# A change to a kernel

A Trainium2 kernel in raw Bass. Each change is traced through the code before it is run; then its result is given, and at the end why.

## The inputs

From the reference program:

~~~python
D_MODEL = 1024
BATCH = 1
SEQ = 256
DEPTH = 1
HEAD_DIM = 64
FOX_HEADS = 8
DIFF_HEADS = 4
FOX_WIDTH = FOX_HEADS * HEAD_DIM
DIFF_WIDTH = DIFF_HEADS * 2 * HEAD_DIM
MIX_WIDTH = FOX_WIDTH + DIFF_WIDTH
IN_WIDTH = 3 * FOX_WIDTH + FOX_HEADS + 3 * DIFF_WIDTH
D_FF = ((8 * D_MODEL // 3 + 255) // 256) * 256
BLOCK_Q = 128
EPS = 1e-6
PLE_DIM = 256
SGU_CHUNK = 128
SGU_GROUPS = 8
SGU_WIDTH = D_MODEL
SGU_GROUP_DIM = SGU_WIDTH // SGU_GROUPS
ATT_HEADS = 16
ATT_WIDTH = ATT_HEADS * HEAD_DIM
MOBA_BLOCK = 256
MOBA_TOPK = 3
Q_CHUNK = 64
REL_BUCKETS = 32
REL_MAX_DIST = 1024
D_FF_2 = 4 * D_MODEL
SPLITS = (SGU_WIDTH, SGU_WIDTH, ATT_WIDTH, ATT_WIDTH, ATT_WIDTH, D_MODEL, D_MODEL)
IN_COLS = sum(SPLITS)
_gather_blocks = jax.vmap(jax.vmap(lambda blocks, idx: blocks[idx]))
_drawn_inputs = setup_inputs
def setup_inputs(seed=0):
    out = dict(first_inputs(seed))
    for name, value in second_inputs(seed + 1).items():
        if name != "x":
            out[name + "_2"] = value
    return out
def setup_inputs(seed=0):
    import zlib
    import numpy as np
    out = dict(_drawn_inputs(seed))
    spreads = {}
    factors = {'ln1_g': 8.0,
     'ln2_g': 8.0,
     'b_f': 8.0,
     'fox_qk_g': 8.0,
     'diff_qk_g': 8.0,
     'diff_lam': 3.128,
     'diff_norm_g': 25.732,
     'ln_v_g_2': 41.912,
     'ln_v_b_2': 64.0,
     'norm_ple_g_2': 200.0,
     'norm_mix_g_2': 8.0,
     'b_sgu_spatial_2': 8.0,
     'rel_bias_2': 27.093,
     'norm_ffn_g_2': 8.0,
     'p_2': 8.0,
     'w_ple_gate_2': 8.0,
     'w_ple_proj_2': 8.0}
    for name, (base, spread) in spreads.items():
        noise = np.random.default_rng([zlib.crc32(name.encode()), seed]).standard_normal(out[name].shape)
        drawn = base * np.exp(spread * noise) if base else spread * noise
        out[name] = __import__('jax').numpy.asarray(drawn.astype(out[name].dtype))
    for name, factor in factors.items():
        out[name] = (out[name] * factor).astype(out[name].dtype)
    return out
~~~

## The kernel

This version passes the check below. Parts that the changes do not touch are left out, as marked.

~~~python
from contextlib import ExitStack
from math import exp as _exp
import numpy as np
import concourse.bass as bass
from concourse import mybir
F32 = mybir.dt.float32
F32R = mybir.dt.float32r
ALU = mybir.AluOpType
ACT = mybir.ActivationFunctionType
AX = mybir.AxisListType.X
P = 128
D = 1024
S = 256
TB = S // P
KC = D // P
HD = 64
FOX, DIFF, MOBA = 8, 4, 16
GATE = HD + FOX
W = 512
DFF = 2816
DFF2 = 4096
EPS = 1e-6
MASKED = -1e30
BUCKETS = 32
LAM_INIT = 0.8 - 0.6 * _exp(0.0)
SKEW = 384
RAW, SPL = 5, 3
STAGE = 19820
C_ID, C_MASK, C_ALIBI, C_HOT = 0, 128, 384, 1408
C_ALL = C_HOT + SKEW
V_LN1, V_B1, V_LN2, V_MIX, V_FFN, V_PLE, V_BS, V_QK, V_DN = 0, 8, 24, 32, 40, 48, 56, 64, 68
V_ALL = 69
V_EARLY = V_LN2
V_C = V_ALL + 3
PAIRS = FOX // 2 + DIFF + MOBA // 2
FOX_P, DIFF_P = FOX // 2, DIFF
BETWEEN = {"fox": (2, 0, 1, 1, 1), 3: (1, 0, 1, 1, 1), "diff": (1, 0, 1, 0, 1), 7: (1, 0, 0, 0, 1),
           "moba": (2, 0, 1, 0, 1), 8: (2, 0, 1, 0, 0), 15: (2, 1, 1, 0, 1)}
def kind_of(u):
    return "fox" if u < FOX_P else "diff" if u < FOX_P + DIFF_P else "moba"
def plan():
    tiles, slabs, order = [], [], []
    def tile(name, n, chunks, operand, width=W):
        tiles.append(dict(name=name, n=n, K=chunks, operand=operand, width=width))
        return len(tiles) - 1
    def slab(T, weight, col, k0, chunks=4, width=W):
        s = len(slabs)
        slabs.append(dict(weight=weight, row=k0 * P, chunks=chunks, col=col, cols=width))
        return [("piece", dict(T=T, k=k0 + j, slab=s, off=j * width, first=j == 0, last=j == chunks - 1))
                for j in range(chunks)]
    def whole(name, n, weight, col, operand, width=W):
        T = tile(name, n, KC, operand, width)
        return slab(T, weight, col, 0, 4, width) + slab(T, weight, col, 4, 4, width) + [("evac", T)]
    def long(name, n, weight, operand, chunks):
        T = tile(name, n, chunks, operand)
        out = []
        for k0 in range(0, chunks, 4):
            out += slab(T, weight, n * W, k0, min(4, chunks - k0))
        return out + [("evac", T)]
    def halves(name, weight, col, operand, ahead, between, after=()):
        Ts = [tile(name, n, KC, operand) for n in range(2)]
        out = slab(Ts[0], weight, col, 0) + ahead + slab(Ts[1], weight, col + W, 0) + between
        for n, T in enumerate(Ts):
            out += slab(T, weight, col + n * W, 4) + [("evac", T)] + (after[n] if after else [])
        return out
    def insert(items, *at):
        out = list(items)
        for pos, steps in sorted(at, reverse=True, key=lambda x: x[0]):
            out[pos:pos] = steps
        return out
    def attention(us, filler, late=()):
        filler = list(filler)
        def fill(n):
            out = []
            while n > 0 and filler:
                it = filler.pop(0)
                out.append(it)
                n -= it[0] in ("piece", "ada")
            while filler and filler[0][0] not in ("piece", "ada"):
                out.append(filler.pop(0))
            return out
        out = []
        for u in us:
            moba, c = kind_of(u) == "moba", BETWEEN.get(u, BETWEEN[kind_of(u)])
            out += [("probs", u)]
            if u != us[-1]:
                out += [("scores", u + 1)]
            if moba and u != us[0]:
                out += [("back", u - 1)]
            out += fill(c[0]) + [("probsT", (u, 0))] + ([("probsT", (u, 1))] if moba else [])
            if u != us[-1]:
                out += [("exp", u + 1)]
            out += fill(c[1])
            if u + 2 <= us[-1]:
                out += [("heads", u + 2)]
            out += fill(c[2])
            if kind_of(u) == "fox":
                out += [("probsT", (u, 1))] + fill(c[3])
            out += [("values", u)] + fill(c[4])
            if u == FOX_P + 2:
                out += [("diffnorm", 0)]
            if u == FOX_P + 3:
                out += [("diffnorm", 1)] + turns("diff", 0, (0,))
        late = filler + list(late)
        if moba:
            out += late[:3] + [("back", us[-1])]
            late = late[3:]
        return out + late
    def turns(kind, n, pairs):
        return [("turn", (kind, n, h)) for h in pairs]
    def parts(kind, n, pairs):
        return [("part", (kind, n, h)) for h in pairs]
    ada = [("ada", j) for j in range(3 * KC)]
    fox = [tile("fox", n, KC, "h") for n in range(3)]
    def rows(j):
        return [("chunk", j), ("rows", j)]
    early = [("split", None)]
    order += [("cond", 0), ("chunk", 0), ("sums0", 0), ("norm", 0), ("rows", 0), ("early", 0), ("xT", 0), ("col", 0), *early,
              ("part0", 0)]
    for j in range(KC):
        slabs.append(dict(weight="w_in", row=j * P, chunks=1, col=0, cols=3 * W))
        step = [("piece", dict(T=fox[n], k=j, slab=j, off=n * W, first=n == 0, last=n == 2)) for n in range(3)]
        if j < KC - 1:
            order += rows(j + 1) + step[:1] + [("xT", j + 1), ("col", j + 1), *early, ("part0", j + 1)]
            order += step[1:]
            order += {KC - 3: [("setup", 0)], KC - 2: [("relbias", 0)]}.get(j, [])
        else:
            order += step[:1] + [("evac", fox[0])] + early + step[1:2] + [("evac", fox[1]), ("vectors", 0)]
            order += step[2:] + [("evac", fox[2])]
    order += early + [("lam", 0), ("fgate", 0), ("unit", 0), ("logf", 0), ("unit", 1)]
    tail = []
    for n in range(3):
        tail += whole("diff", n, "w_in", 3 * W + FOX + n * W, "h")
    tail = insert(tail, (4, early), (6, [("heads", 0)]), (9, early + [("scores", 0), ("heads", 1), ("exp", 0)]),
                  (11, [("unit", 2)]), (20, [("unit", 3)]), *[(20 + j, [ada[8 + j]]) for j in range(6)])
    wo = [tile("w_out", n, KC, "mix") for n in range(2)]
    fill = slab(wo[0], "w_out", 0, 0) + slab(wo[1], "w_out", W, 0)
    tail += insert(fill, *[(2 * j, [ada[14 + j]] + ([("grow", 0)] if j == 2 else [])) for j in range(4)])
    ahead = tail.index(("unit", 2))
    order += tail[:ahead]
    tail = tail[ahead:]
    order += attention(list(range(FOX_P + DIFF_P)), tail, ada[18:20])
    order += ada[20:22] + turns("diff", 0, (1,)) + insert(slab(wo[0], "w_out", 0, 4), (2, [("mod", 1)])) + [("evac", wo[0])]
    order += insert(slab(wo[1], "w_out", W, 4), (1, [("sums", (1, 0))])) + [("evac", wo[1]), ("sums", (1, 1))] + ada[22:24]
    order += [("norm", 1), ("first", 0), ("mod", 2), ("first", 1)]
    order += turns("norm", 1, (0, 1)) + parts("norm", 1, (0, 1)) + [("first", 2), ("first", 3)]
    order += turns("norm", 1, (2, 3)) + [("split", None)] + parts("norm", 1, (2, 3))
    late = []
    for n in range((DFF + W - 1) // W):
        width = min(W, DFF - n * W)
        now = whole("gate", n, "w_gate", n * W, "h", width) + whole("up", n, "w_up", n * W, "h", width)
        order += insert(now, (4, late))
        late = turns("hid", n, range(width // 256))
    order += insert(long("down", 0, "w_down", "hid", DFF // P), (4, late), (8, [("grow", 1)]))
    order += insert(long("down", 1, "w_down", "hid", DFF // P), (6, [("sums", (2, 0)), *turns("norm", 2, (0, 1))]))
    order += [("sums", (2, 1)), ("norm", 2)]
    order += halves("v", "w_in_2", D, "h", turns("norm", 2, (2, 3)), [], [[("spatial", 0)], []])
    order += [("layernorm", 0)]
    for n in (0, 1):
        order += whole("u", n, "w_in_2", n * W, "h")
    for j, name in enumerate(("q", "k", "vatt")):
        for n in (0, 1):
            now = whole(name, n, "w_in_2", 2 * D + j * D + n * W, "h")
            if (j, n) == (2, 1):
                m = FOX_P + DIFF_P
                now = insert(now, (0, [("heads", m)]), (3, [("scores", m), ("heads", m + 1), ("exp", m)]))
            order += now
            if (j, n) == (0, 1):
                order += [("sgu", 0), ("sgu", 1)]
    gates = []
    for n in (0, 1):
        for j, name in enumerate(("ga", "gb")):
            gates += whole(name, n, "w_in_2", 5 * D + j * D + n * W, "h")
    wo = [tile("w_out2", n, KC, "h") for n in range(2)]
    gates = insert(gates, (len(gates) - 7, [("merge", 0)]), (len(gates) - 5, turns("merge", 0, (0, 1))))
    most = slab(wo[0], "w_out_2", 0, 0) + slab(wo[1], "w_out_2", W, 0)
    order += attention(list(range(FOX_P + DIFF_P, PAIRS)), gates, most[:3])
    order += [("merge", 1)] + most[3:6] + turns("merge", 1, (0, 1)) + most[6:]
    order += slab(wo[0], "w_out_2", 0, 4) + [("evac", wo[0])]
    order += insert(slab(wo[1], "w_out_2", W, 4), (2, [("sums", (3, 0)), *turns("norm", 3, (0, 1))]))
    order += [("evac", wo[1]), ("sums", (3, 1)), ("norm", 3)]
    order += halves("ff1", "w_ff1_2", 0, "h", turns("norm", 3, (2, 3)), [])
    turns2 = [turns("hid2", n, (0, 1)) for n in range(DFF2 // W)]
    for n in range(2, DFF2 // W):
        now = whole("ff1", n, "w_ff1_2", n * W, "h")
        order += insert(now, (4, turns2[n - 1] if n > 2 else turns2[0] + turns2[1]))
    order += insert(long("ff2", 0, "w_ff2_2", "hid", DFF2 // P), (4, turns2[-1]), (10, [("pT", 0)]))
    order += insert(long("ff2", 1, "w_ff2_2", "hid", DFF2 // P), (6, [("sums", (4, 0)), *turns("norm", 4, (0, 1))]))
    for n in (0, 1):
        order += long("ple_proj", n, "w_ple_proj_2", "p", 2) + [[("sums", (4, 1)), ("norm", 4)], []][n]
# ... lines 191 to 212 left out
TILES, SLABS, ORDER, TURNS = plan()
assert [p["slab"] for kind, p in ORDER if kind == "piece" and p["first"]] == list(range(len(SLABS)))
LAST_SLAB = {p["T"]: p["slab"] for kind, p in ORDER if kind == "piece"}
STREAM = [it for it in ORDER if it[0] in ("split", "ada", "chunk")]
STREAM_AT = {it: n for n, it in enumerate(STREAM)}
def transfers(it):
    return 2 if it[0] == "chunk" else 1
def spread(ap, n):
    return bass.AP(tensor=ap.tensor, offset=ap.offset, ap=[list(d) for d in ap.ap] + [[0, n]])
def backwards(ap):
    d = [list(x) for x in ap.ap]
    step, n = d[-1]
    return bass.AP(tensor=ap.tensor, offset=ap.offset + step * (n - 1), ap=d[:-1] + [[-step, n]])
def twice(ap):
    d = [list(d) for d in ap.ap]
    return bass.AP(tensor=ap.tensor, offset=ap.offset, ap=[d[0], [0, TB], d[1]])
def slabs_before(step, operand):
    n = 0
    for it in ORDER:
        if it == step:
            return n
        if it[0] == "piece" and it[1]["last"] and TILES[it[1]["T"]]["operand"] == operand:
            n = it[1]["slab"] + 1
    raise ValueError(step)
def turned_head(u, i):
    k = kind_of(u)
    if k == "fox":
        return 2 * u + i
    if k == "diff":
        return FOX + u - FOX_P
    return FOX + DIFF + 2 * (u - FOX_P - DIFF_P) + i
def pair_of_turned(j):
    if j < FOX:
        return j // 2
    if j < FOX + DIFF:
        return FOX_P + j - FOX
    return FOX_P + DIFF_P + (j - FOX - DIFF) // 2
def build(nc, A, out):
    ctx = ExitStack()
    with ctx:
        def sem(name):
            return ctx.enter_context(nc.semaphore(name))
        def sb(name, shape, dt=F32, where=None):
            return (where or ctx).enter_context(nc.sbuf_tensor(name, shape, dt))
        PS = ctx.enter_context(nc.psum_tensor("PS", [P, 8, W], F32))
        skew = nc.dram_tensor("skew_dram", [MOBA, SKEW], F32, kind="Internal")
        g_dram = nc.dram_tensor("g_dram", [2, D], F32, kind="Internal")
# ... lines 260 to 267 left out
        aff1 = sb("aff1", [P, 2, S], F32, gg)
        gg.close()
        alibi = sb("alibi", [P, DIFF, 2 * P], F32, g)
        AB = sb("AB", [P, 4, KC], F32, g)
        wfg = tok1[:, 5].rearrange("p t w -> p (t w)")[:, 0:KC * GATE].rearrange("p (k h) -> p k h", k=KC)
# ... lines 273 to 279 left out
        hrs = sb("hrs", [P, 4, TB * 8], F32, g)
        dss = sb("dss", [P, TB * DIFF], F32, g)
        drs = sb("drs", [P, TB * DIFF], F32, g)
        od = tok1[:, 1]
        g1row = tok1[:, 0].rearrange("p t w -> p (t w)")
# ... lines 285 to 295 left out
        _ = sb("setup_space", [P, 1472], F32, gg)
# ... lines 297 to 299 left out
        _ = sb("relrow_space", [P, 1024], F32, gg)
# ... lines 301 to 340 left out
        _ = sb("stage_space", [P, STAGE])
# ... lines 342 to 352 left out
        lam = sb("lam", [P, 6])
# ... lines 354 to 384 left out
        ab0_made = sem("ab0_made")
        aff_made = sem("aff_made")
        part_hi = sem("part_hi")
        part_lo = sem("part_lo")
        sums0_made = sem("sums0_made")
        gate_w_in = sem("gate_w_in")
        alibi_in = sem("alibi_in")
# ... lines 392 to 494 left out
        def slab_view(t, slot, s):
            m = SLABS[s]
            return t[:, slot, 0:m["chunks"] * m["cols"]]
        def home(s):
            return s % SPL
        def split_view(t, s):
            return t[:, home(s), 0:SLABS[s]["chunks"] * SLABS[s]["cols"]]
        def slabs_under(s):
            return max(0, s - SPL + 1)
        def landed(eng, it):
            n = STREAM_AT[it]
            eng.wait_ge(raw_in[n % RAW], 16 * sum(transfers(STREAM[m]) for m in range(n % RAW, n + 1, RAW)))
            return n % RAW
        def bank0(T):
            return 2 * T if T < 3 else 2 * ((T - 3) % 2)
        def tile_under(T):
            return T - 3 if T < 5 else T - 2
        def tile_ps(T):
            return PS[:, bank0(T):bank0(T) + TB, 0:TILES[T]["width"]]
        def complete(eng, T):
            if T < 2:
                eng.wait_ge(first_done, T + 1)
            else:
                eng.wait_ge(gemm_done, LAST_SLAB[T] + 1)
        def by_rows(T):
            return TILES[T]["name"] in ("w_out", "ple") and TILES[T]["n"] == 1
        def rows_complete(eng, T, t):
            if by_rows(T) and t == 0:
                eng.wait_ge(rows_done, 1 if TILES[T]["name"] == "w_out" else 2)
            else:
                complete(eng, T)
# ... lines 526 to 539 left out
        def turn_bank(q):
            return 4 + (q % 4 if q >= 2 else q % 2)
        def chunk_bank(j):
            return 6 + j % 2
        def row_of(j):
            return mod[:, 0, j % 2 * 256:(j % 2 + 1) * 256]
# ... lines 546 to 559 left out
        def is_affine(key):
            return key[0] == "norm" and key[1] == 1
        def affine(key):
            h = 2 * (key[2] % 2)
            return affb[:, h:h + 2, :]
        def gain_of(key, c):
            kind, n, h = key
            if kind == "norm" and n >= 2:
                v = (V_MIX, V_FFN, V_PLE)[n - 2] + 2 * h + c
                return col[:, v:v + 1]
            if kind == "diff":
                return col[:, V_ALL + 2:V_ALL + 3]
            return 0.5 if kind == "merge" else None
        def heads_of(u):
            k = kind_of(u)
            if k == "moba":
                c = (u - FOX_P - DIFF_P) * P
                return tok2[:, 0, :, c:c + P], tok2[:, 1, :, c:c + P], 0.125, 1.0, (tok2_in, 4)
            j = 0 if k == "fox" else 3
            c = (u if k == "fox" else u - FOX_P) * P
            gq, gk = (V_ALL, V_QK + 1) if k == "fox" else (V_ALL + 1, V_QK + 3)
            return (tok1[:, j, :, c:c + P], tok1[:, j + 1, :, c:c + P],
                    col[:, gq:gq + 1], col[:, gk:gk + 1], (qk_ready, 2 if k == "fox" else 4))
        def scores_sb(u):
            return (sc2 if kind_of(u) == "moba" else sc1)[:, u % 2]
        def probs_T(u):
            return pt2 if kind_of(u) == "moba" else pt1
        def heads_bank(u):
            return 7 if kind_of(u) == "moba" else 4
        def probs_bank(u, n):
            return (4, 6)[n] if kind_of(u) == "moba" else 6
        def squares_of(n, t, h):
            if n in (3, 4):
                return mod[:, t, :]
            return (None, xnb, xnb, None, None, fin)[n][:, t, h * W:(h + 1) * W]
        NSETUP = 6
        NROWS = 10
        QB = ((0, P), (P, 3 * P))
# ... lines 598 to 649 left out
        def _(pe):
            reader = {}
            def take(*banks):
                for b in banks:
                    for s, v in reader.pop(b, ()):
                        pe.wait_ge(s, v)
            def products(out_ap, pairs):
                for n, (a, b) in enumerate(pairs):
                    last = pe.matmul(out_ap, a, b, start=(n == 0), stop=(n == len(pairs) - 1))
                return last
            def operand_ready(T, k):
                name = TILES[T]["operand"]
                if name == "mix":
                    if k < 4:
                        pe.wait_ge(mix_lo, k + 1)
                    else:
                        pe.wait_ge(turn_lo, TURNS[("diff", 0, (k - 4) // 2)] + 1)
                elif TILES[T]["name"] in ("fox", "diff"):
                    pe.wait_ge(part_lo, k + 1)
                elif name == "p":
                    pe.wait_ge(p_lo, 1)
# ... lines 671 to 679 left out
            def operand(T, k, t):
                name = TILES[T]["operand"]
                big = hidT1 if TILES[T]["K"] == DFF // P else hidT2
                src = {"h": hT, "mix": mixT, "p": pT, "hid": big}[name]
                return src[:, 0, k, t * P:(t + 1) * P], src[:, 1, k, t * P:(t + 1) * P]
            for it in ORDER:
# ... lines 686 to 698 left out
                    def product(k, off, t):
                        wh = split_view(whi, s)[:, off:off + width]
                        wl = split_view(wlo, s)[:, off:off + width]
                        ah, al = operand(T, k, t)
                        o = PS[:, bank0(T) + t, 0:width]
                        end = k == TILES[T]["K"] - 1
                        pe.matmul(o, ah, wh, start=(k == 0), stop=False)
                        pe.matmul(o, ah, wl, start=False, stop=False)
                        return pe.matmul(o, al, wh, start=False, stop=end)
# ... lines 708 to 817 left out
                elif kind == "fgate":
                    pe.wait_ge(wfg_lo, 1)
                    pe.wait_ge(part_lo, KC)
                    pe.wait_ge(wfg_hi, 1)
                    take(6)
# ... lines 823 to 863 left out
                elif kind == "probsT":
# ... lines 865 to 869 left out
                    elif kind_of(u) == "diff":
                        pe.wait_ge(diff_p, u - FOX_P + 1)
                    else:
                        pe.wait_ge(exp_done, 2 * a + 2)
# ... lines 874 to 879 left out
                elif kind == "values":
# ... lines 881 to 893 left out
                    else:
                        j = turned_head(u, 0)
                        pe.wait_ge(probs_sb, j + 2)
                        pe.wait_ge(*((tok_in, 3) if kd == "fox" else (tok2_in, 6)))
                        c = (u if kd == "fox" else u - FOX_P - DIFF_P) * P
                        v = (tok1 if kd == "fox" else tok2)[:, 2, :, c:c + P]
                        for t in range(TB):
                            for n in range(2):
                                last = pe.matmul(PS[n * HD:(n + 1) * HD, 5, t * P:S], v[:, t, n * HD:(n + 1) * HD],
                                                 pt[:, (j + n) % 2, t * S:S + t * P], start=t == 0, stop=t == 1)
                        reader[5] = [(value_in, u + 1)] if kd == "fox" else [(ybT_in, u - FOX_P - DIFF_P + 1)]
                    last.then_inc(value_ps, 1)
                elif kind == "back":
                    m = i - FOX_P - DIFF_P
                    take(4)
                    pe.wait_ge(ybT_in, m + 1)
# ... lines 910 to 941 left out
        def _(act):
            own = 0
            act.dma_start(crow[:, :], A["c"].rearrange("a (r q) -> (a r) q", q=P)).then_inc(cond_in, 16)
            act.dma_start(con[:, C_ID:C_ID + P], A["constants"][:, C_ID:C_ID + P]).then_inc(cond_in, 16)
            act.dma_start(vec[V_LN1:V_LN1 + KC, :], A["ln1_g"].rearrange("a (r q) -> (a r) q", q=P)).then_inc(early_in, 16)
            act.dma_start(vec[V_B1:V_B1 + 2 * KC, :], A["b_ada"][:, 0:2 * D].rearrange("a (r q) -> (a r) q", q=P)
                          ).then_inc(early_in, 16)
            def squares(n, h):
                if n == 1:
                    act.wait_ge(rel_out, 16)
                if n in (3, 4):
                    act.wait_ge(sums_made, 4 * (n - 1) + 2 * h)
                for t in range(TB):
                    act.wait_ge(x_done, 2 * (2 * n - 2 + h) + t + 1)
                    act.activation(squares_of(n, t, h), x[:, t, h * W:(h + 1) * W], ACT.Square,
                                   accum_out=nss[:, n, t, h:h + 1]).then_inc(sums_made, 1)
            for it in ORDER:
# ... lines 959 to 975 left out
                elif kind == "cond":
                    act.wait_ge(c_col, 1)
                    act.activation(cond[:, 0, :], col[:, V_C:V_C + KC], ACT.Tanh, scale=0.5).then_inc(cond_th, 1)
                elif kind == "setup":
                    act.wait_ge(zeroed, 1)
                    act.wait_ge(gate_w_in, 32)
                    act.activation(wfgs[:, 0], wfg[:, :, :], ACT.Copy).then_inc(wfg_hi, 1)
                elif kind == "lam":
                    act.wait_ge(lam_dot, 1)
                    act.activation(lam[:, 2:4], lam[:, 0:2], ACT.Exp).then_inc(lam_exp, 1)
                elif kind == "sums" and i != (5, 0):
                    squares(*i)
# ... lines 988 to 990 left out
                elif kind == "part" or kind == "turn" and not is_affine(i):
# ... lines 992 to 1000 left out
                    else:
# ... lines 1002 to 1006 left out
                        else:
# ... lines 1008 to 1010 left out
                            last.then_inc(turn_hi, 1)
                elif kind == "fgate":
                    act.wait_ge(fg_abs, 2)
                    act.activation(fgt[:, 1, :], fgt[:, 1, :], ACT.Exp).then_inc(act_step, 1)
                    own += 1
                    act.wait_ge(act_step, own)
                    act.activation(fgt[:, 1, :], fgt[:, 1, :], ACT.Ln, bias=1.0).then_inc(fg_log, 1)
                elif kind == "logf":
                    act.wait_ge(cum_made, 1)
                    act.wait_ge(zeroed, 2)
                    act.activation(ncum[0:GATE, 0, :], fgt[:, 3, :], ACT.Copy, scale=-1.0).then_inc(ncum_hi, 1)
                elif kind == "heads":
                    u, slot = i, i % 2
                    _, _, gq, gk, _ = heads_of(u)
                    act.wait_ge(heads_ps, u + 1)
                    if u >= 2:
                        act.wait_ge(score_ps, 2 * (u - 1))
                    act.activation(qT[:, slot, 0, :], PS[:, heads_bank(u), 0:S], ACT.Copy, scale=gq)
                    act.activation(kT[:, slot, 0, :], PS[:, heads_bank(u), S:2 * S], ACT.Copy, scale=gk).then_inc(heads_hi, 1)
                elif kind == "exp":
                    sc = scores_sb(i)
                    for n in range(2):
                        a = 2 * i + n
                        for t, (c0, c1) in enumerate(QB):
                            act.wait_ge(smax, 2 * a + t + 1)
                            act.activation(sc[:, n, c0:c1], sc[:, n, c0:c1], ACT.Exp, bias=nmax[:, a, t:t + 1],
                                           scale=-1.0, accum_out=lsum[:, a, t:t + 1]).then_inc(exp_done, 1)
                elif kind == "probsT":
                    u, n = i
                    j = turned_head(u, n)
                    act.wait_ge(probs_ps, j + 1)
                    if j >= 2:
                        act.wait_ge(value_ps, pair_of_turned(j - 2) + 1)
                    act.activation(probs_T(u)[:, j % 2, :], PS[:, probs_bank(u, n), 0:3 * P], ACT.Copy).then_inc(probs_sb, 1)
                elif kind == "values":
                    u, kd = i, kind_of(i)
                    act.wait_ge(value_ps, u + 1)
                    if kd == "fox":
                        if u:
                            act.wait_ge(mix_lo, u)
                        act.activation(valT[:, :], PS[:, 5, 0:S], ACT.Copy).then_inc(value_in, 1)
                        act.wait_ge(value_in, u + 1)
                        act.activation(mixT[:, 0, u, :], valT[:, :], ACT.Copy).then_inc(mix_hi, 1)
                    elif kd == "moba":
                        m = u - FOX_P - DIFF_P
                        if m >= 1:
                            act.wait_ge(back_ps, m)
                        act.activation(ybT, PS[:, 5, 0:S], ACT.Copy).then_inc(ybT_in, 1)
                    else:
                        h = u - FOX_P
                        act.activation(od[:, :, h * P:(h + 1) * P], PS[:, 5, 0:S].rearrange("p (t d) -> p t d", t=TB),
                                       ACT.Copy).then_inc(od_in, 1)
# ... lines 1063 to 1075 left out
                elif kind == "evac":
                    T = i
# ... lines 1078 to 1080 left out
                    def rows(out, func, factor, n):
                        act.wait_ge(norm_rs, n)
                        for t in range(TB):
                            last = act.activation(out[:, t, :], PS[:, bank0(T) + t, :], func, scale=factor[:, n, t:t + 1])
                        return last
                    if name in ("fox", "diff", "v", "u", "q", "k", "vatt", "ga", "gb", "gate", "ff1", "ple_proj"):
                        complete(act, T)
                    if name in ("fox", "diff"):
                        j = n + (0 if name == "fox" else 3)
                        act.activation(tok1[:, j], ps, ACT.Copy).then_inc(tok_in, 1)
# ... lines 1091 to 1099 left out
                    elif name in ("q", "k", "vatt"):
                        j = ("q", "k", "vatt").index(name)
                        rows(tok2[:, j, :, cols], ACT.Copy, rs, 2).then_inc(tok2_in, 1)
                    elif name == "ga":
# ... lines 1104 to 1131 left out
        def _(dve):
            own = [0]
            def then(ins):
                ins.then_inc(dve_step, 1)
                own[0] += 1
                dve.wait_ge(dve_step, own[0])
            def whole(t):
                return t.bitcast(F32)
            dve.memset(table[BUCKETS:BUCKETS + 1, :], MASKED).then_inc(table_set, 1)
            for it in ORDER:
# ... lines 1142 to 1149 left out
                elif kind == "cond":
# ... lines 1151 to 1157 left out
                    dve.tensor_scalar(cond32[:, :, :], spread(cond[:, 1, :], 32), 0.5, None, ALU.mult
                                      ).then_inc(cond_made, 1)
                elif kind == "early":
                    dve.wait_ge(early_ps, 1)
                    dve.tensor_copy(col[:, 0:V_EARLY], PS[:, 5, 0:V_EARLY]).then_inc(early_col, 1)
# ... lines 1163 to 1181 left out
                elif kind == "part0":
                    dve.wait_ge(part_hi, i + 1)
                    dve.wait_ge(aff_made, i + 1)
                    dve.tensor_tensor(hT[:, 1, i, :], aff1[:, i % 2, :], whole(hT[:, 0, i, :]), ALU.subtract
                                      ).then_inc(part_lo, 1)
                elif kind == "vectors":
                    dve.wait_ge(vec_ps, 1)
# ... lines 1189 to 1219 left out
                    def columns(b, j0):
                        return PS[:, b, :].rearrange("p (c j r) -> p j c r", c=4, j=4)[:, j0:j0 + 2, :, 0]
# ... lines 1222 to 1256 left out
                elif kind in ("part", "turn"):
# ... lines 1258 to 1268 left out
                    else:
# ... lines 1270 to 1276 left out
                        else:
# ... lines 1278 to 1281 left out
                            last.then_inc(turn_lo, 1)
                elif kind == "fgate":
                    dve.wait_ge(fg_ps, 1)
                    dve.tensor_scalar(fgt[:, 0, :], PS[0:GATE, 6, 0:S], bf[:, :], None, ALU.add).then_inc(fg_abs, 1)
                    dve.wait_ge(fg_abs, 1)
                    dve.scalar_tensor_tensor(out=fgt[:, 1, :], in0=fgt[:, 0, :], scalar=-1.0, in1=fgt[:, 0, :],
                                             op0=ALU.mult, op1=ALU.min).then_inc(fg_abs, 1)
                elif kind == "logf":
                    dve.wait_ge(fg_log, 1)
                    then(dve.scalar_tensor_tensor(out=fgt[:, 2, :], in0=fgt[:, 0, :], scalar=0.0, in1=fgt[:, 1, :],
# ... lines 1292 to 1296 left out
                    dve.scalar_tensor_tensor(out=ncum[0:GATE, 1, :], in0=fgt[:, 3, :], scalar=-1.0,
                                             in1=whole(ncum[0:GATE, 0, :]), op0=ALU.mult, op1=ALU.subtract
                                             ).then_inc(ncum_lo, 1)
                elif kind == "unit":
                    j = (0, 1, 3, 4)[i]
                    dve.wait_ge(hrs_made, i + 1)
                    dve.wait_ge(tok_in, j + 1)
                    t = tok1[:, j].rearrange("p t (h d) -> p (t h) d", d=HD)
                    dve.tensor_tensor(t, t, spread(hrs[:, i, :], HD), ALU.mult).then_inc(qk_ready, 1)
                elif kind == "heads":
                    u, slot = i, i % 2
                    _, _, gq, gk, _ = heads_of(u)
# ... lines 1309 to 1312 left out
                    dve.scalar_tensor_tensor(out=kT[:, slot, 1, :], in0=PS[:, heads_bank(u), S:2 * S], scalar=gk,
                                             in1=whole(kT[:, slot, 0, :]), op0=ALU.mult, op1=ALU.subtract
                                             ).then_inc(heads_lo, 1)
                elif kind == "scores":
                    u, kd, sc = i, kind_of(i), scores_sb(i)
                    if u == 0:
                        dve.wait_ge(rel_out, 16)
                    for n in range(2):
                        a = 2 * u + n
                        dve.wait_ge(score_ps, a + 1)
                        if u >= 2 and (kd != "moba" or kind_of(u - 2) == "moba"):
                            dve.wait_ge(probs_ps, turned_head(u - 2, n if kind_of(u - 2) != "diff" else 0) + 1)
                        if kd == "fox":
                            if a == 0:
                                dve.wait_ge(setup_in, 16 * NSETUP)
                            bias = [mask[:, P:2 * P], mask]
                        elif kd == "diff":
                            dve.wait_ge(alibi_in, 16)
                            bias = [alibi[:, u - FOX_P, P:2 * P], alibi[:, u - FOX_P, :]]
                        else:
                            if u == FOX_P + DIFF_P:
                                dve.wait_ge(rel_in, 16)
                            h = a - 2 * (FOX_P + DIFF_P)
                            bias = [toep[:, h, 0:P], toep[:, h, :]]
                        for t, (c0, c1) in enumerate(QB):
                            made, score = sc[:, n, c0:c1], PS[:, 5 + n, c0:c1]
                            if kd == "moba":
                                made, score = backwards(made), backwards(score)
                            dve.tensor_tensor_reduce(made, score, bias[t], -1.0, 3e38,
                                                     ALU.add, ALU.min, nmax[:, a, t:t + 1]).then_inc(smax, 1)
                elif kind == "probs":
                    u, kd, sc = i, kind_of(i), scores_sb(i)
                    for n in range(2):
                        a = 2 * u + n
                        dve.wait_ge(exp_done, 2 * a + 2)
                        then(dve.reciprocal(rinv[:, a, :], lsum[:, a, :]))
                        if kd == "fox":
                            for t, (c0, c1) in enumerate(QB):
                                last = dve.tensor_scalar(sc[:, n, c0:c1], sc[:, n, c0:c1], rinv[:, a, t:t + 1], None,
                                                         ALU.mult)
                            last.then_inc(fox_p, 1)
                    if kd == "diff":
                        a = 2 * u
                        if u == FOX_P:
                            dve.wait_ge(lam_made, 1)
                        then(dve.tensor_scalar(rinv[:, a + 1, :], rinv[:, a + 1, :], lam[:, 4:5], None, ALU.mult))
                        for t, (c0, c1) in enumerate(QB):
                            last = dve.tensor_scalar(sc[:, 1, c0:c1], sc[:, 1, c0:c1], rinv[:, a + 1, t:t + 1], None,
                                                     ALU.mult)
                        then(last)
                        for t, (c0, c1) in enumerate(QB):
                            last = dve.scalar_tensor_tensor(out=sc[:, 0, c0:c1], in0=sc[:, 0, c0:c1],
                                                            scalar=rinv[:, a, t:t + 1], in1=sc[:, 1, c0:c1],
                                                            op0=ALU.mult, op1=ALU.subtract)
                        last.then_inc(diff_p, 1)
                elif kind == "values":
                    u, kd = i, kind_of(i)
                    if kd == "fox":
                        dve.wait_ge(mix_hi, u + 1)
                        dve.tensor_tensor(mixT[:, 1, u, :], valT[:, :], whole(mixT[:, 0, u, :]), ALU.subtract
# ... lines 1373 to 1379 left out
                elif kind == "back":
                    m = i - FOX_P - DIFF_P
                    dve.wait_ge(back_ps, m + 1)
                    inv = rinv[:, 2 * i:2 * i + 2, :].rearrange("p n t -> p t n")
# ... lines 1384 to 1425 left out
                elif kind == "evac":
                    T = i
                    name, n, width = TILES[T]["name"], TILES[T]["n"], TILES[T]["width"]
                    ps, cols = tile_ps(T), slice(n * W, (n + 1) * W)
                    if name in ("fox", "diff") and n < 2:
                        m = n + (0 if name == "fox" else 2)
                        dve.wait_ge(sq_in, m + 1)
                        dve.tensor_reduce(hss[:, m, :], sq[:, :, :].rearrange("p t (h d) -> p (t h) d", d=HD), AX,
                                          ALU.add).then_inc(hss_in, 1)
                    elif name in ("w_out", "down"):
                        row, tmp, m = (g1row, sq, n) if name == "w_out" else (g2row[:, :], tmpb, 2 + n)
                        dve.wait_ge(g1_row if name == "w_out" else g2_row, 16)
                        if name == "w_out":
                            dve.wait_ge(dsq_in, DIFF)
                        if n:
                            dve.wait_ge(x_done, 2 * m)
# ... lines 1442 to 1487 left out
        def _(pool):
            own = [0]
            def then(ins):
                ins.then_inc(pool_step, 1)
                own[0] += 1
                pool.wait_ge(pool_step, own[0])
            def inverse_root(dst, sums, width):
                then(pool.tensor_scalar(dst, sums, 1.0 / width, EPS, ALU.mult, ALU.add))
                n = dst.shape[-1]
                return pool.tensor_tensor(dst, dst, expo[:, 0:n], ALU.pow)
            bias = A["b_ada"]
            then(pool.memset(expo[:, :], -0.5))
            then(pool.memset(bf[:, :], 0.0))
            pool.memset(wfg[:, :, FOX:HD], 0.0).then_inc(zeroed, 1)
            pool.wait_ge(zeroed, 1)
            pool.memset(ncum[:, :, :].bitcast(F32), 0.0).then_inc(zeroed, 1)
            for it in ORDER:
                kind, i = it
                if kind == "relbias":
                    pool.wait_ge(rel_row, 1)
                    pool.dma_start(skew.ap(), relrow[:, :]).then_inc(rel_out, 16)
                    for j in range(4):
                        pool.dma_start(mod[32 * j:32 * j + 32, 1:3, :],
                                       bass.AP(tensor=bias.tensor, offset=bias.offset + (4 + j) * W,
                                               ap=[[0, 32], [4 * W, 2], [1, W]])).then_inc(late_bias_in, 16)
                    pool.dma_start(alibi[:, :, :], A["constants"][:, C_ALIBI:C_HOT].rearrange("p (h k) -> p h k", h=DIFF)
                                   ).then_inc(alibi_in, 16)
                elif kind == "final":
                    for t in range(TB):
                        c = slice(t, t + 1)
                        pool.wait_ge(sums_made, 4 * 4 + 2 + t + 1)
                        then(pool.tensor_tensor(nss[:, 5, c, 0], nss[:, 5, c, 0], nss[:, 5, c, 1], ALU.add))
                        inverse_root(nrs[:, 5, c], nss[:, 5, c, 0], D).then_inc(norm_rs, 1)
                elif kind == "norm":
                    n = i
                    if n == 1:
                        for t in range(TB):
                            pool.wait_ge(sums_made, 3 + t)
                            then(pool.tensor_tensor(nss[:, 1, t:t + 1, 0], nss[:, 1, t:t + 1, 0], nss[:, 1, t:t + 1, 1], ALU.add))
                            last = inverse_root(nrs[:, 1, t:t + 1], nss[:, 1, t:t + 1, 0], D)
                            last.then_inc(rs1_made, 1)
                        continue
                    if n:
                        pool.wait_ge(sums_made, 4 * n)
                        then(pool.tensor_tensor(nss[:, n, :, 0], nss[:, n, :, 0], nss[:, n, :, 1], ALU.add))
# ... lines 1533 to 1542 left out
                    if n == 0:
                        pool.wait_ge(norm_rs, 1)
                        pool.dma_start(lamb[:, :, :], A["diff_lam"].to_broadcast([P, 4, HD])).then_inc(setup_in, 16)
                        pool.dma_start(hot[:, :], A["constants"][0:BUCKETS + 1, C_HOT:C_ALL]).then_inc(setup_in, 16)
                        pool.dma_start(table[0:BUCKETS, :], A["rel_bias_2"]).then_inc(setup_in, 16)
                        for r in (0, HD):
                            pool.dma_start(bf[r:r + FOX, :], A["b_f"].rearrange("a h -> h a")).then_inc(setup_in, 16)
                        pool.dma_start(con[:, C_MASK:C_ALIBI], A["constants"][:, C_MASK:C_ALIBI]).then_inc(setup_in, 16)
                    elif n == 2:
                        pool.wait_ge(gemm_done, slabs_before(("norm", 2), "hid"))
                        pool.wait_ge(x_done, 8)
                        pool.dma_start(ws[:, :, :], A["w_sgu_spatial_2"][0].rearrange("g t s -> t g s")
                                       ).then_inc(ws_in, 16)
                        for n, name in enumerate(("ln_v_g_2", "ln_v_b_2")):
                            pool.dma_start(lngb[:, n, :], A[name].to_broadcast([P, D])).then_inc(ln_in, 16)
                    elif n == 3:
                        pool.wait_ge(score_ps, 2 * PAIRS)
                        pool.dma_start(pin[:, :, :], A["p_2"][0, 0].rearrange("(t p) f -> p t f", p=P)).then_inc(p_in, 16)
                    elif n == 4:
                        pool.wait_ge(gemm_done, slabs_before(("norm", 4), "hid"))
                        pool.dma_start(gfin[:, :], A["norm_final_g_2"].rearrange("(a d) -> a d", a=1).to_broadcast([P, D])
                                       ).then_inc(gfin_in, 16)
                elif kind == "unit":
                    pool.wait_ge(hss_in, i + 1)
                    inverse_root(hrs[:, i, :], hss[:, i, :], HD).then_inc(hrs_made, 1)
                elif kind == "grow":
                    pool.wait_ge(mod_in, 1 + i)
                    pool.dma_start(g_dram.ap()[i].rearrange("(j w) -> j w", j=2), mod[64 * i:64 * i + 64:32, 1 + i, :]
                                   ).then_inc(g_out, 16)
                    pool.wait_ge(g_out, 16 * (i + 1))
                    if i == 0:
                        pool.wait_ge(heads_ps, FOX_P)
                    else:
                        pool.wait_ge(gemm_done, slabs_before(it, "hid"))
                    pool.dma_start((g1row, g2row[:, :])[i], g_dram.ap()[i:i + 1, :].to_broadcast([P, D])
                                   ).then_inc((g1_row, g2_row)[i], 16)
                elif kind == "diffnorm":
                    c = slice(2 * TB * i, 2 * TB * (i + 1))
                    pool.wait_ge(dsq_in, 2 * i + 2)
                    inverse_root(drs[:, c], dss[:, c], 2 * HD).then_inc(drs_made, 1)
                elif kind == "spatial":
                    pool.wait_ge(ws_in, 16)
                    pool.affine_select(out=ws[:, :, :], in_=ws[:, :, :], compare_op=ALU.is_ge, fill=0.0, base=0,
                                       pattern=[[0, 8], [-1, P]], channel_multiplier=1).then_inc(ws_low, 1)
                elif kind == "layernorm":
# ... lines 1588 to 1599 left out
def q_affine(key):
    return key[2]
def constants():
    c = np.zeros((P, C_ALL), np.float32)
    c[:, C_ID:C_ID + P] = np.eye(P)
    dist = P + np.arange(P)[:, None] - np.arange(2 * P)[None, :]
    c[:, C_MASK:C_MASK + 2 * P] = np.where(dist >= 0, 0.0, MASKED)
    for h in range(DIFF):
        slope = 2.0 ** (-8.0 * (h + 1) / DIFF)
        c[:, C_ALIBI + h * 2 * P:C_ALIBI + (h + 1) * 2 * P] = np.where(dist >= 0, -slope * dist, MASKED)
    far = np.arange(SKEW) - (P - 1)
    exact = BUCKETS // 2
# ... lines 1612 to 1614 left out
    bucket = np.where(far < 0, BUCKETS, np.where(far < exact, np.maximum(far, 0), np.minimum(large, BUCKETS - 1)))
    c[bucket, C_HOT + np.arange(SKEW)] = 1.0
    return c
_INS = ["x", "c", "ln1_g", "ln2_g", "w_ada", "b_ada", "w_in", "b_f", "fox_qk_g", "diff_qk_g", "diff_lam",
# ... lines 1619 to 1621 left out
def kernel(**inputs):
# ... lines 1623 to 1626 left out
    for name in _INS + ["constants"]:
        a = constants() if name == "constants" else np.ascontiguousarray(inputs[name])
        arrays[f"in_{name}"] = a
        args[name] = nc.dram_tensor(f"in_{name}", a.shape, mybir.dt.from_np(a.dtype), kind="ExternalInput").ap()
    result = nc.dram_tensor("out_x", (1, S, D), F32, kind="ExternalOutput").ap()
# ... lines 1632 to 1635 left out
~~~

## The check

Each version is built for the chip and then run in the instruction-level simulator with its race detector on. The run must end, and the outputs must be finite and agree with the reference within bounds. A version can fail by a data race, a semaphore race, a deadlock, NaN or inf, wrong values, a read of memory that it has not written, or a refusal by the build. The simulator fills memory that was never written with NaN and refuses most reads of bytes that still belong to an earlier tile. The race detector takes semaphore waits and drains, with what follows from them, as order. Queue order serves between TensorE's matmuls and transposes, except in the row-tile case below; on another engine it does not order a compute instruction's write after an earlier compute instruction's read, whatever the distance. It also counts as data races, when nothing orders them, two engines on one PSUM bank and 32-partition quadrant, reads included; two matmuls from different row tiles of one tiling mode into one bank and quadrant; and two Pool instructions in which different Q7 cores both read or both write the same 16 partitions, the cores being counted from each operand's start partition. A wait on an engine's compute instruction covers its earlier compute instructions. Most reads of SBUF or PSUM bytes last written under another tensor's name are refused, padding included.

## Change 1, to the kernel above

~~~diff
--- before.py
+++ after.py
@@ -34,7 +34,7 @@
 V_C = V_ALL + 3
 PAIRS = FOX // 2 + DIFF + MOBA // 2
 FOX_P, DIFF_P = FOX // 2, DIFF
-BETWEEN = {"fox": (2, 0, 1, 1, 1), 3: (1, 0, 1, 1, 1), "diff": (1, 0, 1, 0, 1), 7: (1, 0, 0, 0, 1),
+BETWEEN = {"fox": (2, 1, 0, 1, 1), 2: (2, 0, 1, 1, 1), 3: (2, 0, 1, 1, 0), "diff": (2, 0, 1, 0, 1), 6: (2, 0, 1, 0, 0), 7: (1, 0, 1, 0, 0),
            "moba": (2, 0, 1, 0, 1), 8: (2, 0, 1, 0, 0), 15: (2, 1, 1, 0, 1)}
 def kind_of(u):
     return "fox" if u < FOX_P else "diff" if u < FOX_P + DIFF_P else "moba"
@@ -82,15 +82,11 @@
         out = []
         for u in us:
             moba, c = kind_of(u) == "moba", BETWEEN.get(u, BETWEEN[kind_of(u)])
-            out += [("probs", u)]
             if u != us[-1]:
                 out += [("scores", u + 1)]
             if moba and u != us[0]:
                 out += [("back", u - 1)]
-            out += fill(c[0]) + [("probsT", (u, 0))] + ([("probsT", (u, 1))] if moba else [])
-            if u != us[-1]:
-                out += [("exp", u + 1)]
-            out += fill(c[1])
+            out += fill(c[0]) + [("probsT", (u, 0))] + ([("probsT", (u, 1))] if moba else []) + fill(c[1])
             if u + 2 <= us[-1]:
                 out += [("heads", u + 2)]
             out += fill(c[2])
@@ -123,23 +119,23 @@
         if j < KC - 1:
             order += rows(j + 1) + step[:1] + [("xT", j + 1), ("col", j + 1), *early, ("part0", j + 1)]
             order += step[1:]
-            order += {KC - 3: [("setup", 0)], KC - 2: [("relbias", 0)]}.get(j, [])
+            order += {KC - 5: [("setup", 0)], KC - 4: [("relbias", 0)], KC - 3: [("vectors", 0)]}.get(j, [])
         else:
-            order += step[:1] + [("evac", fox[0])] + early + step[1:2] + [("evac", fox[1]), ("vectors", 0)]
+            order += step[:1] + [("evac", fox[0])] + early + step[1:2] + [("evac", fox[1])]
             order += step[2:] + [("evac", fox[2])]
-    order += early + [("lam", 0), ("fgate", 0), ("unit", 0), ("logf", 0), ("unit", 1)]
+    order += [("fgate", 0), ("unit", 0), ("unit", 1), ("logf", 0)] + early
     tail = []
     for n in range(3):
         tail += whole("diff", n, "w_in", 3 * W + FOX + n * W, "h")
-    tail = insert(tail, (4, early), (6, [("heads", 0)]), (9, early + [("scores", 0), ("heads", 1), ("exp", 0)]),
-                  (11, [("unit", 2)]), (20, [("unit", 3)]), *[(20 + j, [ada[8 + j]]) for j in range(6)])
+    tail = insert(tail, (6, [("heads", 0)]), (9, [("scores", 0), ("heads", 1), ("lam", 0)]),
+                  (14, [("unit", 2)]), (21, [("unit", 3)]), *[(13 + 2 * j, [ada[8 + j]]) for j in range(7)])
     wo = [tile("w_out", n, KC, "mix") for n in range(2)]
     fill = slab(wo[0], "w_out", 0, 0) + slab(wo[1], "w_out", W, 0)
-    tail += insert(fill, *[(2 * j, [ada[14 + j]] + ([("grow", 0)] if j == 2 else [])) for j in range(4)])
-    ahead = tail.index(("unit", 2))
+    tail += insert(fill, *[(2 * j, [ada[15 + j]] + ([("grow", 0)] if j == 2 else [])) for j in range(4)])
+    ahead = tail.index(("lam", 0)) + 4
     order += tail[:ahead]
     tail = tail[ahead:]
-    order += attention(list(range(FOX_P + DIFF_P)), tail, ada[18:20])
+    order += attention(list(range(FOX_P + DIFF_P)), tail, ada[19:20])
     order += ada[20:22] + turns("diff", 0, (1,)) + insert(slab(wo[0], "w_out", 0, 4), (2, [("mod", 1)])) + [("evac", wo[0])]
     order += insert(slab(wo[1], "w_out", W, 4), (1, [("sums", (1, 0))])) + [("evac", wo[1]), ("sums", (1, 1))] + ada[22:24]
     order += [("norm", 1), ("first", 0), ("mod", 2), ("first", 1)]
@@ -163,7 +159,7 @@
             now = whole(name, n, "w_in_2", 2 * D + j * D + n * W, "h")
             if (j, n) == (2, 1):
                 m = FOX_P + DIFF_P
-                now = insert(now, (0, [("heads", m)]), (3, [("scores", m), ("heads", m + 1), ("exp", m)]))
+                now = insert(now, (0, [("heads", m)]), (3, [("scores", m), ("heads", m + 1)]))
             order += now
             if (j, n) == (0, 1):
                 order += [("sgu", 0), ("sgu", 1)]
@@ -1027,7 +1023,7 @@
                         act.wait_ge(score_ps, 2 * (u - 1))
                     act.activation(qT[:, slot, 0, :], PS[:, heads_bank(u), 0:S], ACT.Copy, scale=gq)
                     act.activation(kT[:, slot, 0, :], PS[:, heads_bank(u), S:2 * S], ACT.Copy, scale=gk).then_inc(heads_hi, 1)
-                elif kind == "exp":
+                elif kind == "scores":
                     sc = scores_sb(i)
                     for n in range(2):
                         a = 2 * i + n
@@ -1340,8 +1336,6 @@
                                 made, score = backwards(made), backwards(score)
                             dve.tensor_tensor_reduce(made, score, bias[t], -1.0, 3e38,
                                                      ALU.add, ALU.min, nmax[:, a, t:t + 1]).then_inc(smax, 1)
-                elif kind == "probs":
-                    u, kd, sc = i, kind_of(i), scores_sb(i)
                     for n in range(2):
                         a = 2 * u + n
                         dve.wait_ge(exp_done, 2 * a + 2)
~~~

### Trace

1. The hunks, in diff order.
 - `BETWEEN`: only the filler counts handed to `fill` around each attention unit.
 - `attention`: drops `("probs", u)` and `("exp", u + 1)`; `c[1]` filler now follows the probsT items directly.
 - Prologue: `setup` moves from j=5 to j=3, `relbias` from j=6 to j=4, `vectors` from after `evac fox[1]` to j=5. Touches `relrow`, `skew`, `mod[:,1:3]`, `alibi`, `col`, and their PSUM banks.
 - Order after fox: `unit 1` precedes `logf`; `lam` leaves.
 - `tail`: two `early` splits and `exp 0` go; `lam`, `unit 2`, `unit 3` and the ada chunks move; `ahead` is counted from `lam`.
 - MoBA entry loses `exp m`.
 - ACT runs the Exp code at `scores`; DVE runs the probs code at the end of `scores`.

2. Merged scores: can the engines wait in a circle? For u+1=1, PE scores 1 precedes probsT(0,0). DVE waits `score_ps` 3 and 4, increments `smax` to 8, then waits `exp_done` at 2a+2 = 6 and 8. ACT at `scores` 1 waits `smax` 2a+t+1 = 5..8 and nothing later. DVE's slot wait `probs_ps, turned_head(u - 2, ...)` applies only for u>=2: for u=2 it names pair 0, whose probsT stands before scores 2 on PE. The last fox/diff trip, u=7, names pair 5, also earlier. No circle appears in the printed lines.

3. Merged scores: do the probabilities overwrite something live? The buffer is `[:, u % 2]`; unit u+1 uses the other half from unit u, whose transposes come next. The same `probs_ps` waits protect the half of u-1 before `tensor_tensor_reduce` writes it, so the later in-place multiply is covered too. `u, kd, sc` in the joined body are already bound by the scores branch, so the removed assignment leaves no hole.

4. MoBA middle trip, u=10: ORDER has scores 11, back 9, probsT (10,0), (10,1). PE's back 9 waits `ybT_in` 2, incremented by ACT at values 9, before ACT reaches scores 11. DVE's back 9 follows scores 11, which waits only on the Exp of 11. ACT's scores 11 stands before probsT 10. The chain runs forward.

5. `lam`: ACT waits `lam_dot`, and DVE at the first diff unit (u=4) waits `lam_made`. The DVE use lies after position 9 of `tail`, since scores 4 is emitted inside `attention`. The DVE body of `lam` is left out, but the order of its producer and first printed consumer holds.

6. `unit 1` before `logf`: DVE's unit 1 waits `hrs_made` 2 and `tok_in` 2, from Pool and ACT items that precede it. `logf` waits `fg_log` 1, from ACT's fgate. No printed line makes unit 1 depend on logf.

7. Splits: two `("split", None)` items are gone, and the lines following `plan` that may use them are left out; nothing is concluded. The PSUM bank of `vectors` is also left out. At j=5 banks 0 to 5 hold the open fox sums (`bank0` gives 0, 2, 4), so only 6 and 7 would be free; this cannot be settled.

8. Prologue, `relbias`. The loop body for j is `rows(j + 1)`, one piece, `xT`, `col`, `early`, `part0` for j+1, two pieces, then the inserted item. Old: relbias after j=6, therefore after `("part0", 7)`, the last part0. New: relbias after j=4, therefore after `("part0", 5)`; parts 6 and 7 come later. Does anything in relbias need part0 to be over?

9. Pool's relbias waits `rel_row` 1, starts the skew store and four bias loads, then `pool.dma_start(alibi[:, :, :], ...)`. No printed wait on `part_lo` or `aff_made` stands before that load. So where does `alibi` lie? The code reads `aff1 = sb("aff1", [P, 2, S], F32, gg)`, then `gg.close()`, then `alibi = sb("alibi", [P, DIFF, 2 * P], F32, g)`. Closing frees gg's bytes, and the Bass scope rule makes them available, so `alibi` starts where gg began. `alibi` takes 4*256*4 = 4096 bytes; `aff1` takes 2*256*4 = 2048.

10. Could other gg tensors, in the left-out lines, push `aff1` beyond `alibi`? Next above is `AB`, whose semaphore name `ab0_made` suggests it is live in this prologue, then, past left-out lines, small `hrs`, `dss`, `drs`, then `setup_space` of 5888 bytes. The setup DMAs begin at `norm 0`, before any `part0`, so their bytes would already have clashed with `aff1` in the passing code. The placement that fits the passing version is `aff1` under `alibi`, safe then because relbias came after part0 7.

11. The new trip. After part0 5, relbias raises `rel_row` and Pool starts the alibi DMA. DVE and the producer of `aff_made` go on with item 6: `aff1[:, 0, :]` is written, then DVE reads it in `dve.wait_ge(aff_made, i + 1)` followed by `aff1[:, i % 2, :] ... ALU.subtract`. Item 7 does the same with slot 1. The first consumer of `alibi_in` is the diff branch of scores, much later. So the DMA write of `alibi` and the writes and reads of `aff1` for 6 and 7 have no order between them in the printed code. The Trainium skill says that the semaphore's full count is what shows that a DMA's data has landed; nobody waits for it here. Even a benign timing would leave `aff1` values inside `alibi`, which the first diff unit reads.

12. Remaining place: the `mod[:, 1:3, :]` bias loads also start earlier. `row_of` uses only `mod[:, 0, ...]`, so chunks 6 and 7 do not touch those bytes.

13. Weighing: the merged attention order holds in printed lines. The earlier relbias removes the only visible protection between `alibi` and `aff1`, and both slots are used again in parts 6 and 7. The overlap is inferred from the allocation scopes, with left-out lines that could in principle shift it. A data race is to be expected first; a refused read through the other tensor's name is the next possibility, and an unseen bank clash in `vectors` would also count as a race.

Verdict before the run: it fails with a data race (chance of passing: 14 in 100).

### Result

The version failed with a data race.

~~~text
RaceCondition: Single-core race (core 0)
WRITE(aff1) without proper synchronization with prior op WRITE(alibi) that updates alibi_in to 16, but this WRITE only waited on alibi_in >= 0. The prior op is SDMA packets on SWDGE queue 0 (qPoolDynamic) engines 0,1,2,3,4,5,6,7,8,9,10,11,12,13,14,15 (#11 on engine 0).
Prior Instruction I-7788 :  PL DMACopy out=[dt.float32@alibi_set:[[1024, 128], [1, 1024]]] in=[dt.float32@in_constants_set+384:[[1792, 128], [1, 1024]]] queue=qPoolDynamic mode=Copy oob_is_err=True cce_op=AluOpType.bypass single_packet=False ant_dge_precooked=False  update:S[alibi_in]+=16
Current Instruction I-6481 : DVE TensorScalarPtr wait:S[ab0_made]>=8 out=[dt.float32@aff1_set:[[512, 128], [1, 256]]] in=[dt.float32@PS_set+3328:[[4096, 128], [1, 256]], dt.float32@AB_set+6:[[32, 128], [1, 1]], dt.float32@AB_set+14:[[32, 128], [1, 1]]] op0=AluOpType.mult reverse0=False op1=AluOpType.add reverse1=False apply_transpose=False is_tensor_scalar_addr=False is_scalar_tensor_tensor=False is_tensor_tensor_scan=False negate_second_output=False  update:S[aff_made]++1
~~~

## Trying a fix

Step 11 found this fault: I-7788 is relbias's alibi load, I-6481 item 6's aff1 write (AB columns 6 and 14), now after it. The load must wait for the eighth part_lo, since each part0 follows both aff1 reads. Waiting at the load keeps relbias early.

~~~diff
--- before.py
+++ after.py
@@ -1505,4 +1505,5 @@
                                        bass.AP(tensor=bias.tensor, offset=bias.offset + (4 + j) * W,
                                                ap=[[0, 32], [4 * W, 2], [1, W]])).then_inc(late_bias_in, 16)
+                    pool.wait_ge(part_lo, KC)
                     pool.dma_start(alibi[:, :, :], A["constants"][:, C_ALIBI:C_HOT].rearrange("p (h k) -> p h k", h=DIFF)
                                    ).then_inc(alibi_in, 16)
~~~

The eighth part_lo follows all aff1 writes, DVE's subtractions and, through part_hi, the producer's reads, so the load can no longer meet them. Pool's next printed item is unit 0, after every part0, and the skew and bias transfers are issued before the wait, so no circle appears. The main risk is a hidden second fault: the bank used by the moved vectors, or the left-out relbias and split lines. Chance of passing: 66 in 100.

The patched version deadlocked.

~~~text
DeadlockException: Deadlock detected!
simulate(): machine quiescent with 29 timeline(s) still parked — deadlock:
  Core 0: DVE waits for PE, PE waits for DVE.
  Core 0: DVE is stuck at I-6660 (EventSemaphore, just before kernel.py:1307): heads_ps (Sem175) is 4 and must be >= 5. PE I-1068 (Matmult, kernel.py:832) would add 1, but comes 3 instructions after I-1065, where PE is stuck; 11 more instructions would add to it.
  Core 0: PE is stuck at I-1065 (Matmult, kernel.py:832): qk_ready (Sem174) is 3 and must be >= 4. DVE I-6665 (TensorTensor, kernel.py:1301) would add 1, but comes 4 instruct
~~~

### A second try, on top of the first

The aff1 race no longer shows; a second fault that it hid does. DVE stands at heads 4 with heads_ps 4 and needs 5. PE must supply it, but waits at the same item for qk_ready 4 and has 3. The fourth increment is DVE's unit 3, four instructions later; the message is cut there. In `tail`, base position 21 holds ada 12, then unit 3. Units 0 and 1 of attention consume the filler through ada 11; trip 2 takes pieces 19 and 20, emits heads 4, then ada 12 with unit 3. The change's position 21 together with its moved ada chunks sets this off. Unit 3 must precede heads 4 and follow the diff 1 evac at 17. Position 20 supplies both while keeping the ada spacing and fill counts.

~~~diff
--- before.py
+++ after.py
@@ -129,5 +129,5 @@
         tail += whole("diff", n, "w_in", 3 * W + FOX + n * W, "h")
     tail = insert(tail, (6, [("heads", 0)]), (9, [("scores", 0), ("heads", 1), ("lam", 0)]),
-                  (14, [("unit", 2)]), (21, [("unit", 3)]), *[(13 + 2 * j, [ada[8 + j]]) for j in range(7)])
+                  (14, [("unit", 2)]), (20, [("unit", 3)]), *[(13 + 2 * j, [ada[8 + j]]) for j in range(7)])
     wo = [tile("w_out", n, KC, "mix") for n in range(2)]
     fill = slab(wo[0], "w_out", 0, 0) + slab(wo[1], "w_out", W, 0)
~~~

Unit 3 now falls between pieces 19 and 20, inside the first fill of trip 2, so qk_ready reaches 4 before DVE waits at heads 4. Its tok_in and hss_in inputs come from the evac already placed in trip 1. Counted onward, the diff 2 evac precedes values 4 and grow follows ada 17. Faults further on, in the left-out ada, merge or bank lines, remain the risk. Chance of passing: 77 in 100.

The patched version passed the check.

The pass shows that both faults are gone in the simulator; it was not run on a chip. The wait and the new position of `unit` 3 cure them. The moved `relbias` stays early, but its `alibi` load now waits for the eighth `part_lo`; no run tested that wait alone to the end. "AB columns 6 and 14" is false: a row has `KC` = 8 columns, so both are column 6, of rows 0 and 1. "Both aff1 reads", through `part_hi`, guessed at left-out lines.

## Why change 1 failed

The race is that the `alibi` load and the accesses of `aff1` share bytes and have no order between them. Either the load must be issued after the last of those accesses, or they must be ordered after its completion, for example by a wait for its full semaphore count, at which, by the Trainium skill's page on DMA, its data has landed. Here only the first order keeps the values that the diff units read from `alibi`. Before the change the load's place behind `("part0", 7)` protected it, likely carried by `pool.wait_ge(rel_row, 1)`, whose increment is left out.

A chip could be harmed too: data landing between chunk 6's write and its reads corrupts `hT`, and data landing before the write leaves `aff1` values in `alibi`. Not run on a chip.

The second fault has its own rule: an item that raises a count must stand before the first item on its own engine that depends, through another engine, on that count. `heads_of` asks for all four `qk_ready` increments for the diff units, and DVE runs both the `unit` items and `heads`. Before the change `("unit", 3)` stood at base position 20, so that the filler reached it before heads 4.

The trace in hindsight. Steps 8 to 11 decided the race: the load falls after `("part0", 5)`, `aff1` is reused for items 6 and 7, and the message names item 6.

Step 11 is false in "Even a benign timing would leave `aff1` values inside `alibi`": a DMA landing after the last `aff1` read leaves both intact.

The overlap in steps 9 and 10 was inferred across left-out lines; the message settles it. Step 10's placement of the setup destinations was a guess. Its "safe then because relbias came after part0 7" gave the order without its carrier, likely `rel_row`.

Step 1 listed the move of `unit 3` and the new `BETWEEN` counts, but no later step counted the filler against `heads`. So step 13's "the merged attention order holds in printed lines" is false for the order that the change produces: heads 4 came before `unit 3`, and the first try's run ended in that deadlock.

Step 4 is false in "waits only on the Exp of 11": DVE's scores 11 also waits `score_ps` and the `probs_ps` of pair 9. Both belong to items ahead of back 9, so the chain still runs forward. Step 6 says that `hrs_made` 2 comes from an item that precedes `unit` 1, but Pool raises it in `unit` 1 itself; this does not change the order found there.

Step 7 left the splits and the bank of `vectors` open. The patched version keeps both the dropped splits and the move of `vectors`, and it ran clean in the simulator.

To carry over. When a DMA is moved earlier, find which tensor of a closed scope shares its destination bytes, and check that the load is ordered after that tensor's last access, by its own wait or an explicit drain or by a chain of these, not merely that its own first consumer comes late. When filler counts or positions change, count the filler out trip by trip, and check that each item that raises a count is emitted before any item on its own engine that depends, directly or through another engine, on that count.
